# A change to a kernel

A Trainium2 kernel in raw Bass. Each change is traced through the code before it is run; then its result is given, and at the end why.

## The inputs

From the reference program:

~~~python
D_MODEL = 1024
BATCH = 1
SEQ = 512
DEPTH = 1
MIX_WIDTH = D_MODEL
ATTN_WIDTH = D_MODEL // 2
GDN_WIDTH = MIX_WIDTH - ATTN_WIDTH
DIFF_HEAD_DIM = 128
DIFF_QK_DIM = DIFF_HEAD_DIM // 2
DIFF_HEADS = ATTN_WIDTH // DIFF_HEAD_DIM
ATTN_BLOCK = 128
GDN_HEAD_DIM = 128
GDN_HEADS = GDN_WIDTH // GDN_HEAD_DIM
CONV_WIDTH = 4
GDN_CHUNK = 64
IN_COLS = 3 * ATTN_WIDTH + 4 * GDN_WIDTH + 2 * GDN_HEADS
N_KEYS = 128
N_EXPERTS = N_KEYS * N_KEYS
PEER_HEADS = 8
PEER_TOPK = 16
PEER_KEY_DIM = 256
PEER_HALF = PEER_KEY_DIM // 2
PEER_BLOCK = 128
MOD_CHUNKS = 6
NORM_EPS = 1e-6
NEG_INF = -1e30
kernel_name = "hymba_diffattn_gdn_peer_layer"
_drawn_inputs = setup_inputs
def setup_inputs(seed: int = 0) -> dict:
    key = jax.random.key(seed)
    ks = jax.random.split(key, 24)
    D = D_MODEL
    def nrm(k, shape, scale):
        return jax.random.normal(k, shape, jnp.float32) * scale
    dt = jnp.exp(jax.random.uniform(ks[10], (DEPTH, GDN_HEADS), jnp.float32,
                                    minval=math.log(1e-3), maxval=math.log(1e-1)))
    return {
        "x": nrm(ks[0], (BATCH, SEQ, D), 1.0),
        "c": nrm(ks[1], (BATCH, D), 1.0),
        "w_mod": nrm(ks[2], (DEPTH, D, MOD_CHUNKS * D), 0.5 * D ** -0.5),
        "b_mod": nrm(ks[3], (DEPTH, MOD_CHUNKS * D), 0.01),
        "pre_mix_gain": 1.0 + nrm(ks[4], (DEPTH, D), 0.02),
        "post_mix_gain": 1.0 + nrm(ks[5], (DEPTH, D), 0.02),
        "pre_ffn_gain": 1.0 + nrm(ks[6], (DEPTH, D), 0.02),
        "post_ffn_gain": 1.0 + nrm(ks[7], (DEPTH, D), 0.02),
        "w_in": nrm(ks[8], (DEPTH, D, IN_COLS), D ** -0.5),
        "conv_w": nrm(ks[9], (DEPTH, CONV_WIDTH, 3 * GDN_WIDTH), CONV_WIDTH ** -0.5),
        "a_log": jnp.log(jax.random.uniform(ks[11], (DEPTH, GDN_HEADS), jnp.float32,
                                             minval=1.0, maxval=16.0)),
        "dt_bias": dt + jnp.log(-jnp.expm1(-dt)),
        "lambda_q1": nrm(ks[12], (DEPTH, DIFF_QK_DIM), 0.1),
        "lambda_k1": nrm(ks[13], (DEPTH, DIFF_QK_DIM), 0.1),
        "lambda_q2": nrm(ks[14], (DEPTH, DIFF_QK_DIM), 0.1),
        "lambda_k2": nrm(ks[15], (DEPTH, DIFF_QK_DIM), 0.1),
        "attn_norm_gain": 1.0 + nrm(ks[16], (DEPTH, DIFF_HEAD_DIM), 0.02),
        "gdn_norm_gain": 1.0 + nrm(ks[17], (DEPTH, GDN_HEAD_DIM), 0.02),
        "w_out": nrm(ks[18], (DEPTH, MIX_WIDTH, D), MIX_WIDTH ** -0.5),
        "w_query": nrm(ks[19], (DEPTH, D, PEER_HEADS * PEER_KEY_DIM), D ** -0.5),
        "sub_keys": nrm(ks[20], (DEPTH, PEER_HEADS, 2, N_KEYS, PEER_HALF), PEER_HALF ** -0.5),
        "expert_down": nrm(ks[21], (DEPTH, N_EXPERTS, D), D ** -0.5),
        "expert_up": nrm(ks[22], (DEPTH, N_EXPERTS, D), D ** -0.5),
    }
def setup_inputs(seed=0):
    import zlib
    import numpy as np
    out = dict(_drawn_inputs(seed))
    spreads = {}
    factors = {'post_ffn_gain': 8.0, 'lambda_q2': 4.591, 'gdn_norm_gain': 3.018}
    for name, (base, spread) in spreads.items():
        noise = np.random.default_rng([zlib.crc32(name.encode()), seed]).standard_normal(out[name].shape)
        drawn = base * np.exp(spread * noise) if base else spread * noise
        out[name] = __import__('jax').numpy.asarray(drawn.astype(out[name].dtype))
    for name, factor in factors.items():
        out[name] = (out[name] * factor).astype(out[name].dtype)
    return out
~~~

## The kernel

This version passes the check below. Parts that the changes do not touch are left out, as marked.

~~~python
import math
from contextlib import ExitStack
import concourse.bass as bass
from concourse import mybir
F32 = mybir.dt.float32
F32R = mybir.dt.float32r
BF16 = mybir.dt.bfloat16
I32 = mybir.dt.int32
U32 = mybir.dt.uint32
ALU = mybir.AluOpType
ACT = mybir.ActivationFunctionType
AX_X = mybir.AxisListType.X
P = 128
D = 1024
SEQ = 512
KD = D // P
NB = SEQ // P
H = 4
HD = 128
QK = 64
CH = 128
NCH = SEQ // CH
CJ = 64
EPS = 1e-6
NEG = -1e30
LOWEST = -3.4e38
LAMBDA_INIT = 0.8 - 0.6 * math.exp(0.0)
PH = 8
TOPK = 16
N_TILES = 128
T_VA, T_Z, T_KQ, T_GDN, T_OUT, T_QUERY = 0, 4, 8, 16, 28, 36
SLOT0 = T_KQ + 2
N_MOD = 48
T_DOWN = 52
T_UP = T_DOWN + N_TILES
T_ALL = T_UP + N_TILES
RAW = 4
SPLIT = 2
AHEAD = RAW + 2
WSLOT = 4
BEST = [9 + 24 * b for b in range(NB)]
NG = NB - 1
TD = NG * P
ROWS = 8
PICKS = PH * TOPK
APICK = 8
MGROUP = 32
DOWN_BANK = (6, 7, 4, 5)
GATE_TILE = 116
# ... lines 50 to 55 stand in the diff
def mod_order(m):
    half, r = divmod(m, 24)
    return (3 * half + r % 2, r // 2) if r < 16 else (3 * half + 2, r - 16)
def build(nc, x, c, mod_tiles, mod_bias_col, gain_cols, in_tiles,
          ba_w, conv_col, a_log, dt_bias, lambdas, head_gain_cols, out_tiles, query_tiles, keys_t,
          expert_tiles, out):
    act_dram = nc.dram_tensor("act_scratch", (N_TILES, P, SEQ), F32).ap()
    gate_flat = nc.dram_tensor("gate_scratch", (CELLS + NG * P * PICKS,), F32).ap()
    gate_dram = gate_flat[0:CELLS].rearrange("(n p t) -> n p t", n=N_TILES, p=P)
    x1_dram = nc.dram_tensor("x1_scratch", (NB, P, D), F32).ap()
    with ExitStack() as ctx:
        def sem(name):
            return ctx.enter_context(nc.semaphore(name))
        cursor = [17408]
        def at(name, shape, dt, offset=None):
            size = 2 if dt == BF16 else 4
            for n in shape[1:]:
                size *= n
            offset = cursor[0] if offset is None else offset
            cursor[0] = offset + (size + 31) // 32 * 32
            assert cursor[0] <= 229344, (name, cursor[0])
            return nc.alloc_sbuf_tensor_at(name, shape, dt, offset=offset)
        ident = at("ident", [P, P], F32)
        acol = at("acol", [P, 2, KD], F32)
        bcol = at("bcol", [P, 2, KD], F32)
        gaincol = at("gaincol", [P, 4, KD], F32)
        modbcol = at("modbcol", [P, 6, KD], F32)
        small = at("small", [P, 64], F32)
        iota16 = at("iota16", [P, TOPK], BF16)
        iotaN = at("iotaN", [P, P], F32)
        gate_m_at = cursor[0]
        gate_m = at("gate_m", [P, D], F32)
        gate_f = at("gate_f", [P, D], F32)
        raw = at("raw", [P, RAW, D], F32)
        whi = at("whi", [P, SPLIT, D], F32R)
        wlo = at("wlo", [P, SPLIT, D], F32R)
        acts = cursor[0]
        act_hi = at("act_hi", [P, KD, SEQ], F32R)
        act_lo = at("act_lo", [P, KD, SEQ], F32R)
        phase = cursor[0]
        xn = at("xn", [P, NB, D], F32)
        kbeg = at("kbeg", [P, NB, 512], F32, phase)
        kdec = at("kdec", [P, NB, 512], F32)
        modx = at("modx", [P, 4, D], F32, phase)
        l2r = at("l2r", [P, 8, SEQ], F32, phase)
        modr = at("modr", [P, 8, D], F32)
        cursor[0] -= 4 * D * 4
        onat = at("onat", [P, NB, D], F32, cursor[0] - 4 * D * 4)
        xs2 = at("xs2", [P, NB, D], F32, cursor[0] - 4 * D * 4)
        kq = cursor[0]
        kaT = at("kaT", [P, H, SEQ], F32)
        qaT = at("qaT", [P, H, SEQ], F32)
        osq = at("osq", [P, NB * D], F32, kq)
        va_at = cursor[0]
        va = at("va", [P, NB, 512], F32)
        zs = at("zs", [P, NB, 512], F32)
        k_at = cursor[0] + 4 * SEQ * 4
        qkvT = at("qkvT", [P, 12, SEQ], F32)
        u = at("u", [P, NB, 512], F32, cursor[0] - 4 * SEQ * 4)
        t_base = cursor[0]
        Tm = at("Tm", [P, NB, 512], F32)
        TT = at("TT", [P, NB, 512], F32)
        PM = at("PM", [P, NB, 512], F32)
        after_t = cursor[0]
        bias = at("bias", [P, 2, 512], F32, t_base)
        pr = at("pr", [P, 2, 2, 512], F32)
        pT = at("pT", [P, 2, 512], F32)
        rel = at("rel", [P, 512], F32)
        negm = at("negm", [P, 512], F32)
        wk = at("wk", [P, 4, 512], F32, t_base + 2 * 512 * 4)
        vbeta = at("vbeta", [P, NB, 512], F32, after_t)
        c_row = at("c_row", [P, D], F32, after_t + D * 4)
        masks = at("masks", [P, 10, P], F32)
        state = at("state", [P, 512], F32)
        vnew = at("vnew", [P, 512], F32)
        ones = at("ones", [P, P], F32, cursor[0] - 512 * 4)
        mrow = at("mrow", [P, 576], F32, cursor[0] + 3 * P * 4)
        gsm = at("gsm", [P, 288], F32)
        baw = at("baw", [P, KD, 8], F32)
        modcol = at("modcol", [P, 6, KD], F32)
# ... lines 136 to 193 left out
        aout = at("aout", [P, 2, SEQ], F32)
# ... lines 195 to 334 left out
        s_act = sem("gelu_done")
        s_ast = [sem(f"act_stored{i}") for i in range(2)]
# ... lines 337 to 370 left out
        def _(sp):
            dq = sp.dma_start
            dq(c_row[:], c.partition_broadcast(P)).then_inc(s_crow, 16)
            for b in range(NB):
                dq(xn[:, b, :], x[b]).then_inc(s_x, 16)
            for dst, src in [(gaincol[:], gain_cols), (modbcol[:], mod_bias_col), (baw[:], ba_w)]:
                dq(dst, src).then_inc(s_c, 16)
            def load_mod(m):
                if m == 16:
                    sp.wait_ge(s_xT, KD)
                if 8 <= m < 16:
                    sp.wait_ge(s_modu, m - 7)
                if 20 <= m < 24:
                    sp.wait_ge(s_modu, m - 3)
                if m == 24:
                    sp.wait_ge(s_av, H * NB)
                if 26 <= m < 40:
                    sp.wait_ge(s_uw, NB)
                if 32 <= m < 40:
                    sp.wait_ge(s_modu, m - 7)
                dst, landed, _ = mod_slot(m)
                dq(dst, mod_tiles[m]).then_inc(landed, 16)
            def load_raw(n, src):
                if n >= RAW:
                    sp.wait_ge(s_lo, n - RAW + 1)
                dq(raw[:, n % RAW, :], src).then_inc(s_raw[n % RAW], 16)
            for m in range(16):
                load_mod(m)
                if m % 4 == 3:
                    for n in (m // 2 - 1, m // 2):
                        load_raw(n, in_tiles[4 * (n % 2) + n // 2])
            for dst, src in [(mrow[:, 0:48], conv_col),
                             (hgain, head_gain_cols),
                             (alog4, a_log.partition_broadcast(P)),
                             (dt4, dt_bias.partition_broadcast(P)),
                             (lam_in, lambdas.partition_broadcast(P))]:
                dq(dst, src).then_inc(s_hc, 16)
            for n in range(T_KQ, T_OUT):
                for m in range(2 * n, min(2 * n + 2, 24)):
                    load_mod(m)
                load_raw(n, in_tiles[n])
            for n in range(4):
                load_raw(T_OUT + n, out_tiles[n])
            gate_cells = gate_flat[0:CELLS].rearrange("(p q) -> p q", p=P)
            sp.wait_ge(s_zm, 1)
            for q in range(TD * P // (NB * SEQ)):
                dq(gate_cells[:, q * NB * SEQ:(q + 1) * NB * SEQ], zeros[:]).then_inc(s_zst, 16)
            for m in range(24, 32):
                load_mod(m)
            for n in range(4, 8):
                load_raw(T_OUT + n, out_tiles[n])
                for m in range(2 * n + 24, 2 * n + 26):
                    load_mod(m)
            sp.wait_ge(s_on, NB)
            for b in range(NB):
                dq(xn[:, b, :], x[b]).then_inc(s_xr, 16)
            for n in range(4):
                load_raw(T_QUERY + n, query_tiles[n])
            for b in range(NB):
                sp.wait_ge(s_x1[b], 1)
                dq(x1_dram[b], xn[:, b, :]).then_inc(s_x1o, 16)
            sp.wait_ge(s_hlo, 2 * KD)
            sp.wait_ge(s_x1o, 16 * NB)
            dq(keys[:], keys_t).then_inc(s_key, 16)
            for n in range(4, 16):
                load_raw(T_QUERY + n, query_tiles[n])
            for n in range(AHEAD):
                load_raw(T_DOWN + n, expert_tiles[n])
            def down_tiles(t0, count):
                with sp.Fori(0, count // 4) as i:
                    for j in range(4):
                        t = i * 4 + (t0 + j)
                        sp.wait_ge(s_act, t + 1)
                        dq(act_dram[t], aout[:, j % 2, :]).then_inc(s_ast[j % 2], 16)
                        sp.wait_ge(s_lo, t + (T_DOWN + AHEAD - RAW + 1))
                        slot = (T_DOWN + AHEAD + j) % RAW
                        dq(raw[:, slot, :], expert_tiles[t + AHEAD]).then_inc(s_raw[slot], 16)
            def gates_in(t, j):
                dq(a_in[:, j, :], act_dram[t, :, 0:TD]).then_inc(s_ain[j], 16)
                dq(g_in[:, j, :], gate_dram[t]).then_inc(s_gin[j], 16)
            down_tiles(0, 8)
            for m in range(40, N_MOD):
                load_mod(m)
            down_tiles(8, N_TILES - 12)
            sp.wait_ge(s_idx, 1)
            for r in range(2):
                sp.wait_ge(s_sct[r], 8 * PICKS * NG)
            for r in range(2):
                sp.wait_ge(s_ast[r], 16 * 4)
            for r in range(RAW):
                gates_in(r, r)
            down_tiles(N_TILES - 4, 4)
            for r in range(2):
                sp.wait_ge(s_ast[r], 16 * (N_TILES // 2))
            def up_tile(t, j, raw_more, gates_more):
                slot = (T_UP + AHEAD + j) % RAW
                if raw_more:
                    sp.wait_ge(s_lo, t + (T_UP + AHEAD - RAW + 1))
                    dq(raw[:, slot, :], expert_tiles[t + (N_TILES + AHEAD)]).then_inc(s_raw[slot], 16)
                if gates_more:
                    sp.wait_ge(s_cf, t + RAW)
                    gates_in(t + 2 * RAW - 1, (j + RAW - 1) % RAW)
            for r in range(RAW - 1):
                sp.wait_ge(s_cf, r + 1)
                gates_in(r + RAW, r)
            with sp.Fori(0, N_TILES // 4 - 2) as i:
                for j in range(4):
                    up_tile(i * 4 + j, j, True, True)
            for b in range(NB):
                dq(x1[:, b, :], x1_dram[b]).then_inc(s_x1l, 16)
            for t in range(N_TILES - 8, N_TILES):
                up_tile(t, t % 4, t + AHEAD < N_TILES, t + 2 * RAW - 1 < N_TILES)
            for b in FINISH:
                for half in range(2):
                    if b == FINISH[-1] or half == 0:
                        sp.wait_ge(s_yo[b], half + 1)
                    if b == FINISH[-1]:
                        w = slice(half * 512, (half + 1) * 512)
                        dq(out[b][:, w], yo[:, b, w]).then_inc(s_out, 16)
                    elif half == 0:
                        dq(out[b], yo[:, b, :]).then_inc(s_out, 16)
            sp.wait_ge(s_out, 16 * (NB + 1))
        @block.gpsimd
        def _(pool):
            g = nc.gpsimd
            g.memset(ident[:], 0.0)
            g.memset(ones[:], 1.0)
            g.memset(small[:, 0:1], EPS)
            g.iota(xij[:, 0, :], pattern=[[0, P]], base=0, channel_multiplier=1)
            g.iota(xij[:, 1, :], pattern=[[1, P]], base=0, channel_multiplier=0)
            g.iota(rel[:], pattern=[[-1, 512]], base=384, channel_multiplier=1,
                   allow_small_or_imprecise_dtypes=True)
            g.iota(iota16[:], pattern=[[1, TOPK]], base=0, channel_multiplier=0,
                   allow_small_or_imprecise_dtypes=True)
            g.iota(iotaN[:], pattern=[[1, P]], base=0, channel_multiplier=0,
                   allow_small_or_imprecise_dtypes=True)
            g.iota(tokcol, pattern=[[P, NB]], base=0, channel_multiplier=1,
                   allow_small_or_imprecise_dtypes=True)
            g.drain()
            g.affine_select(out=ident[:], in_=ident[:], compare_op=ALU.not_equal, fill=1.0, base=0,
                            pattern=[[-1, P]], channel_multiplier=1).then_inc(s_pool, 1)
            def lo(n, j):
                pool.wait_ge(s_hi, n + 1)
                g.tensor_tensor(wlo[:, j % SPLIT, :], raw[:, j % RAW, :],
                                whi[:, j % SPLIT, :].bitcast(F32), ALU.subtract).then_inc(s_lo, 1)
            def lows(t0, t1):
                with pool.Fori(0, (t1 - t0) // RAW) as i:
                    for j in range(RAW):
                        lo(i * RAW + (t0 + j), t0 + j)
            def by_head(ap):
                return ap.rearrange("p (h n) -> p h n", h=H)
            pool.wait_ge(s_lo, T_KQ)
            lows(T_KQ, T_OUT)
            pool.wait_ge(s_sc, H * NB)
            g.memset(zeros[:], 0.0).then_inc(s_zm, 1)
            pool.wait_ge(s_kg, 2 * NB)
            for t in range(NB):
                q = qkvT[:, 0:H, t * P:(t + 1) * P]
                last = g.tensor_tensor(q, q, by_head(egT[:, t, :]), ALU.mult)
            last.then_inc(s_qg, 1)
            pool.wait_ge(s_uw, NB)
            for c in range(NCH - 1):
                pool.wait_ge(s_st, c + 1)
                g.tensor_tensor(by_head(carried), by_head(state[:]),
                                g_last[:, 4 * c:4 * c + 4].unsqueeze(2).to_broadcast([P, H, P]),
                                ALU.mult).then_inc(s_car, 1)
                if c == 1:
                    pool.wait_ge(s_ams, 2)
                for b in {1: (0,), 2: (1, 2, 3)}.get(c, ()):
                    o = by_head(onat[:, b, 0:512])
                    g.tensor_tensor(o, o, o_ms[:, 8 * b:8 * b + 4].unsqueeze(2).to_broadcast([P, H, P]),
                                    ALU.mult).then_inc(s_ona, 1)
            lows(T_OUT, T_QUERY)
            pool.wait_ge(s_xr, 16 * NB)
            for b in (0, 2):
                pool.wait_ge(s_yg, b // 2 + 1)
                g.tensor_tensor(xn[:, b, :], xn[:, b, :], xs2[:, b, :], ALU.add).then_inc(s_x1[b], 1)
            lows(T_QUERY, T_DOWN)
            for n in range(T_DOWN, T_DOWN + 2):
                pool.wait_ge(s_hi, n + 1)
                g.tensor_tensor(wlo4[:, n % WSLOT, :], raw[:, n % RAW, :],
                                whi4[:, n % WSLOT, :].bitcast(F32), ALU.subtract).then_inc(s_lo, 1)
            act_cells = act_dram.rearrange("n p s -> (n p s)").unsqueeze(1)
            expert_rows = expert_tiles.rearrange("n p d -> (n p) d")
            gate_cells = gate_flat.unsqueeze(1)
            pool.wait_ge(s_zst, 16 * TD * P // (NB * SEQ))
            for b in range(NG):
                for k in range(PICKS):
                    if k % MGROUP == 0:
                        pool.wait_ge(s_mrg, (b * PICKS + k) // MGROUP + 1)
# ... lines 561 to 566 stand in the diff
                        in_=merged[:, b, k:k + 1], in_offset=None).then_inc(s_sct[q % 2], 16)
            def gather_acts(q):
                if q >= 2:
                    pool.wait_ge(s_csp, q - 1)
                for k in range(q * APICK, (q + 1) * APICK):
                    g.indirect_dma_start(
                        out=asp[:, k:k + 1], out_offset=None, in_=act_cells,
                        in_offset=bass.IndirectOffsetOnAxis(ap=idx_act[:, k:k + 1], axis=0)
                    ).then_inc(s_asp[q % 2], 16)
            def gather_rows(q):
                for k in range(q * APICK, (q + 1) * APICK):
                    if k >= ROWS:
                        pool.wait_ge(s_axpy, k - ROWS + 1)
                    g.indirect_dma_start(
                        out=rows[:, k % ROWS, :], out_offset=None, in_=expert_rows,
                        in_offset=bass.IndirectOffsetOnAxis(ap=idx_row[:, k:k + 1], axis=0)
                    ).then_inc(s_rowl[k % ROWS // 2], 16)
            pool.wait_ge(s_idx, 1)
            gather_rows(0)
            for r in range(2):
                pool.wait_ge(s_ast[r], 16 * (N_TILES // 2))
            gather_acts(0)
            for q in range(1, PICKS // APICK):
                gather_acts(q)
                gather_rows(q)
        @block.scalar
        def _(act):
            sc = nc.scalar
            def hi(n):
                raw_wait(act, n)
                if n >= T_DOWN:
                    sc.copy(whi4[:, n % WSLOT, :], raw[:, n % RAW, :]).then_inc(s_hi, 1)
                    return
                if n >= SPLIT:
                    act.wait_ge(s_used, n - SPLIT + 1)
                sc.copy(whi[:, n % SPLIT, :], raw[:, n % RAW, :]).then_inc(s_hi, 1)
            act.wait_ge(s_crow, 16)
            sc.activation(gate_f[:], c_row[:], ACT.Silu).then_inc(s_cc, 1)
            act.wait_ge(s_pool, 1)
            sc.activation(rx[:, 0:1], eps_t, ACT.Sqrt)
            act.wait_ge(s_x, 16 * NB)
            for b in range(2):
                sc.activation(qkvT[:, 0:2, :], xn[:, b, :].rearrange("p (a n) -> p a n", a=2),
                              ACT.Square, accum_out=ssq[:, b:b + 1]).then_inc(s_ssq, 1)
                act.wait_ge(s_ssq, b + 1)
            act.wait_ge(s_xsd, 2)
            sc.activation(rstd, ssq, ACT.Sqrt, scale=1.0 / D, bias=eps_t).then_inc(s_rt, 1)
            act.wait_ge(s_rst, 1)
            for b in range(2):
                last = sc.mul(xn[:, b, :], xn[:, b, :], rstd[:, b:b + 1])
            last.then_inc(s_xs, 1)
            def x_copied(k):
                act.wait_ge(s_xT, k + 1)
                sc.copy(qkvT[:, k, :], bank[k][:]).then_inc(s_xcp, 1)
            def h_made(k):
                act.wait_ge(s_cols, k // 2 + 1)
                if k >= 4:
                    act.wait_ge(s_hlo, k - 3)
                if k < 2:
                    act.wait_ge(s_xT, k + 1)
                else:
                    act.wait_ge(s_xcp, k - 1)
                sc.activation(wk[:, k % 4, :], bank[k][:] if k < 2 else qkvT[:, k, :], ACT.Identity,
                              bias=bcol[:, 0, k:k + 1], scale=acol[:, 0, k:k + 1]).then_inc(s_hf, 1)
                act.wait_ge(s_hf, k + 1)
                sc.copy(act_hi[:, k, :], wk[:, k % 4, :]).then_inc(s_hhi, 1)
            hi(0)
            x_copied(2)
            x_copied(3)
            act.wait_ge(s_c, 16 * 3)
            act.wait_ge(s_xij, 1)
            h_made(0)
            h_made(1)
            hi(1)
            for k in range(4, KD):
                x_copied(k)
            sc.copy(baw_hi[:], baw[:]).then_inc(s_bas, 1)
            hi(2)
            h_made(2)
            h_made(3)
# ... lines 647 to 816 left out
            def y_square(b, half):
                return sc.activation(osq[:, (2 * b + half) * 512:(2 * b + half + 1) * 512],
                                     bank[4 * half + b][:], ACT.Square,
                                     accum_out=ssq2[:, 2 * b + half:2 * b + half + 1])
            for n in range(T_OUT + 4, T_OUT + 6):
                hi(n)
            for b in range(NB):
                y_square(b, 0)
            for n in range(T_OUT + 6, T_QUERY):
                hi(n)
            for b in range(NB + 1):
                if b < NB:
                    if b < NB - 1:
                        act.wait_ge(s_yb, b + 1)
                    else:
                        act.wait_ge(s_used, T_QUERY)
                    y_square(b, 1).then_inc(s_yq, 1)
                if b >= 1:
                    act.wait_ge(s_ym, b)
                    sc.activation(rstd[:, b - 1:b], rstd[:, b - 1:b], ACT.Sqrt).then_inc(s_yr, 1)
            def x1_square(b):
                act.wait_ge(s_x1[b], 1)
                sc.activation(osq[:, b * D:(b + 1) * D], xn[:, b, :], ACT.Square,
                              accum_out=ssq[:, b:b + 1]).then_inc(s_ssq, 1)
            def x1_sqrt(pair):
                act.wait_ge(s_msq, 1 + pair)
                r = rx[:, 2 * pair:2 * pair + 2]
                sc.activation(r, r, ACT.Sqrt).then_inc(s_rt, 1)
            def x1_scale(b):
                act.wait_ge(s_rx, b // 2 + 1)
                sc.mul(xs2[:, b, :], xn[:, b, :], rx[:, b:b + 1]).then_inc(s_xs, 1)
            x1_square(0)
            x1_square(1)
            hi(T_QUERY)
            x1_square(2)
            x1_sqrt(0)
            x1_square(3)
            x1_sqrt(1)
            x1_scale(2)
            hi(T_QUERY + 1)
            shifted(1, hfl2)
            for n in range(16):
                act.wait_ge(s_used, T_QUERY + n + 1)
                if n >= 2:
                    act.wait_ge(s_qs, n - 1)
                sc.copy(qTs[:, n % 2, :], bank[n % 4][:]).then_inc(s_qT, 1)
                hi(T_QUERY + n + 2)
            def hi_of_down(i, j, t0):
                n = T_DOWN + 3 + t0 + j
                act.wait_ge(s_raw[n % RAW], i * 16 + 16 * (n // RAW + 1))
                sc.copy(whi4[:, n % WSLOT, :], raw[:, n % RAW, :]).then_inc(s_hi, 1)
            def gelu_of(i, j, t0, guarded=True):
                act.wait_ge(s_used, i * 4 + (T_DOWN + t0 + j + 1))
                if guarded:
                    act.wait_ge(s_ast[j % 2], i * 32 + 16 * ((t0 + j) // 2))
                sc.activation(aout[:, j % 2, :], bank[DOWN_BANK[j]][:], ACT.Gelu).then_inc(s_act, 1)
            def down_tiles(t0, count):
                with act.Fori(0, count // 4) as i:
                    for j in range(4):
                        hi_of_down(i, j, t0)
                        gelu_of(i, j, t0)
            def picked_exp(b):
                act.wait_ge(s_best, b + 1)
                sc.activation(pick[:, 2, :], best[:].rearrange("p h k -> p (h k)"),
                              ACT.Exp).then_inc(s_gexp, 1)
            hi(T_DOWN + 2)
            for j in range(4):
                hi_of_down(0, j, 0)
                gelu_of(0, j, 0, j >= 2)
            at_tile = 4
            for b in range(NB):
                down_tiles(at_tile, BEST[b] - 1 - at_tile)
                at_tile = BEST[b] - 1
                picked_exp(b)
            down_tiles(at_tile, GATE_TILE - at_tile)
            gate_copy(1)
            down_tiles(GATE_TILE, N_TILES - 4 - GATE_TILE)
            def round_coef(t, j):
                act.wait_ge(s_cf, t + 1)
                sc.copy(chi[:, j % WSLOT, :], coef[:, j % WSLOT, :]).then_inc(s_chi, 1)
            for j in range(4):
                hi_of_down(0, j, N_TILES - 4)
                gelu_of(0, j, N_TILES - 4)
                if j >= 1:
                    round_coef(j - 1, j - 1)
            def up_ahead(t, i, j, more):
                if more:
                    act.wait_ge(s_used, t + T_UP)
                    round_coef(t + 3, j + 3)
                    n = T_UP + 3 + j
                    act.wait_ge(s_raw[n % RAW], i * 16 + 16 * (n // RAW + 1))
                    sc.copy(whi4[:, n % WSLOT, :], raw[:, n % RAW, :]).then_inc(s_hi, 1)
            with act.Fori(0, N_TILES // 4 - 1) as i:
                for j in range(4):
                    up_ahead(i * 4 + j, i, j, True)
            up_ahead(N_TILES - 4, N_TILES // 4 - 1, 0, True)
            def out_square(b, half):
                w = slice(half * 512, (half + 1) * 512)
                return sc.activation(yo[:, b, w], ysp[:, w] if b == NG else bank[2 * b + half][:],
                                     ACT.Square, accum_out=ssq2[:, 2 * b + half:2 * b + half + 1])
            for n, b in enumerate(FINISH):
                for half in range(2):
                    if b < NG:
                        act.wait_ge(s_yb, NB - 1 + 2 * b + half + 1)
                    elif half == 0:
                        act.wait_ge(s_axpy, PICKS)
                    last = out_square(b, half)
                last.then_inc(s_yq, 1)
                act.wait_ge(s_ym, NB + n + 1)
                sc.activation(rstd[:, b:b + 1], rstd[:, b:b + 1], ACT.Sqrt).then_inc(s_yr, 1)
        @block.tensor
        def _(pe):
            mm = nc.tensor.matmul
            def split_wait(n):
                pe.wait_ge(s_lo, n + 1)
            def column_tile(slot, out_bank, h_low=None, whi=whi, wlo=wlo):
                for k in range(KD):
                    if h_low is not None:
                        pe.wait_ge(s_hlo, h_low + k + 1)
                    w = slice(k * P, (k + 1) * P)
                    mm(out_bank[:], whi[:, slot, w], act_hi[:, k, :], start=(k == 0), stop=False)
                    mm(out_bank[:], whi[:, slot, w], act_lo[:, k, :], start=False, stop=False)
                    last = mm(out_bank[:], wlo[:, slot, w], act_hi[:, k, :], start=False,
                              stop=(k == KD - 1))
                last.then_inc(s_used, 1)
            def natural_tile(slot, q, banks, block_done=None):
                for b in range(NB):
                    for kk in range(2):
                        k = 2 * q + kk
                        w = slice(kk * 512, (kk + 1) * 512)
                        a = slice(b * P, (b + 1) * P)
                        mm(banks[b][:], act_hi[:, k, a], whi[:, slot, w], start=(k == 0), stop=False)
                        mm(banks[b][:], act_hi[:, k, a], wlo[:, slot, w], start=False, stop=False)
                        last = mm(banks[b][:], act_lo[:, k, a], whi[:, slot, w], start=False,
                                  stop=(k == KD - 1))
                    if block_done is not None and b < NB - 1:
                        last.then_inc(block_done, 1)
                last.then_inc(s_used, 1)
            pe.wait_ge(s_pool, 1)
            pe.wait_ge(s_ssq, 1)
            for _ in range(WARM):
                mm(bank[0][:, 0:P], ident[:], ident[:], start=True, stop=True)
            pe.wait_ge(s_xs, 1)
            pe.wait_ge(s_xsd, 3)
            for k in range(KD):
                for b in range(NB):
                    last = nc.tensor.transpose(bank[k][:, b * P:(b + 1) * P],
                                               xn[:, b, k * P:(k + 1) * P], ident[:])
                last.then_inc(s_xT, 1)
            for n in range(T_KQ):
                split_wait(n)
                pe.wait_ge(s_hlo, n // 2 * 2 + 2)
                if n < 2:
                    pe.wait_ge(s_xcp, (2, 6)[n])
                natural_tile(n % SPLIT, n // 2, bank[4:8] if n % 2 else bank[0:4])
            pe.wait_ge(s_nat, NB)
            pe.wait_ge(s_bas, 2)
            for k in range(KD):
                mm(bank[2][0:8, :], baw_hi[:, k, :], act_hi[:, k, :], start=(k == 0), stop=False)
                mm(bank[2][0:8, :], baw_hi[:, k, :], act_lo[:, k, :], start=False, stop=False)
                last = mm(bank[2][0:8, :], baw_lo[:, k, :], act_hi[:, k, :], start=False,
                          stop=(k == KD - 1))
            last.then_inc(s_baT, 1)
            for n in range(T_KQ, SLOT0):
                split_wait(n)
                column_tile(n % SPLIT, bank[n % 2])
            pe.wait_ge(s_bac, 1)
            for b in range(NB):
# ... lines 985 to 1267 left out
            def down_tile(i, j, free):
                t = i * 4 + j
                pe.wait_ge(s_lo, t + (T_DOWN + 1))
                if free:
                    pe.wait_ge(s_act, t - 3)
# ... lines 1273 to 1282 left out
            with pe.Fori(GATE_TILE // 4 - 1, N_TILES // 4) as i:
# ... lines 1284 to 1296 left out
            def up_tile(t, j, start):
                pe.wait_ge(s_lo, t + (T_UP + 1))
                pe.wait_ge(s_clo, t + 1)
                for b in range(NG):
                    if start and b == 2:
                        pe.wait_ge(s_act, N_TILES)
# ... lines 1303 to 1307 left out
            with pe.Fori(1, N_TILES // 4 - 1) as i:
                for j in range(4):
                    up_tile(i * 4 + j, j, False)
            for t in range(N_TILES - 4, N_TILES - LAST):
                up_tile(t, t % 4, False)
            for b in range(NG):
                for half in range(2):
                    for t in range(N_TILES - LAST, N_TILES):
# ... lines 1316 to 1318 left out
                        last = up_half(t, b, half, False, t == N_TILES - 1)
                    last.then_inc(s_yb, 1)
        @block.vector
        def _(dve):
# ... lines 1323 to 1702 left out
            split = [T_DOWN + 2]
# ... lines 1704 to 1743 left out
            def sparse_picks():
                ts(idx_row[:], esp[:], float(N_TILES * P), None, ALU.add)
                ts(idx_act[:], esp[:], float(SEQ), tokcol[:, NG:NB], ALU.mult, ALU.add)
                v.tensor_copy(gsp[:], pick[:, 2, :]).then_inc(s_idx, 1)
            def merge(b):
                for k in range(0, PICKS, 8):
# ... lines 1750 to 1754 left out
                stt(out=spare[:], in0=spare[:], scalar=float(CELLS + b * P * (PICKS - 1)), in1=cell[:],
# ... lines 1756 to 1763 left out
                for k in range(PICKS):
# ... lines 1765 to 1772 left out
            def retrieve(b):
# ... lines 1774 to 1788 left out
                assert split[0] == T_DOWN + BEST[b] + 1, (b, split[0] - T_DOWN)
# ... lines 1790 to 1828 left out
            dve.wait_ge(s_lo, T_DOWN + 2)
# ... lines 1830 to 1865 left out
            for t in range(N_TILES - 3):
                clo_of(t + 3)
                while added < min(PICKS, (t - 4) * 11 // 10):
# ... lines 1869 to 1871 left out
                if t + 5 < N_TILES:
                    coef_of(t + 5)
            while added < PICKS:
# ... lines 1875 to 1896 left out
def kernel(**inputs):
# ... lines 1898 to 1915 left out
    down = a["expert_down"][0].reshape(N_TILES, P, KD, P).transpose(0, 3, 2, 1).reshape(N_TILES, P, D)
    up = a["expert_up"][0].reshape(N_TILES, P, D)
    arrays = {
# ... lines 1919 to 1936 left out
        "expert_tiles": np.concatenate([down, up]),
# ... lines 1938 to 1948 left out
~~~

## The check

Each version is built for the chip and then run in the instruction-level simulator with its race detector on. The run must end, and the outputs must be finite and agree with the reference within bounds. A version can fail by a data race, a semaphore race, a deadlock, NaN or inf, wrong values, a read of memory that it has not written, or a refusal by the build. The simulator fills memory that was never written with NaN and refuses most reads of bytes that still belong to an earlier tile.

## Change 1, to the kernel above

~~~diff
--- before.py
+++ after.py
@@ -50,6 +50,8 @@
 GATE_BANK = (6, 0)
 CELLS = N_TILES * P * TD
 SGROUP = 8
+PER_TILE = 3
+FIRST_PACED = 14
 LAST = 2
 WARM = 10
 FINISH = (3, 0, 1, 2)
@@ -561,6 +563,9 @@
                     q = (b * PICKS + k) // SGROUP
                     if k % SGROUP == 0 and q >= 2:
                         pool.wait_ge(s_sct[q % 2], 16 * SGROUP * (q // 2))
+                    pace = FIRST_PACED + (b * PICKS + k) // PER_TILE
+                    if (b * PICKS + k) % PER_TILE == 0 and pace <= N_TILES:
+                        pool.wait_ge(s_act, pace)
                     g.indirect_dma_start(
                         out=gate_cells,
                         out_offset=bass.IndirectOffsetOnAxis(ap=idx_cell[:, b, k:k + 1], axis=0),
~~~

### Trace

1. Hunk 1 adds the constants `PER_TILE = 3` and `FIRST_PACED = 14`. Hunk 2, in the GpSimd scatter loop, adds `pace = FIRST_PACED + (b * PICKS + k) // PER_TILE` and, at every third pick while `pace <= N_TILES`, `pool.wait_ge(s_act, pace)` before the scatter DMA. It touches semaphore `s_act` as a new waiter; no buffer, bank, shape or index changes.

2. Values of the new wait. `NG` is 3 and `PICKS` is 8 * 16 = 128, so the loop numbers its scatters x = 0 to 383.
   - x = 0 waits for `s_act` >= 14, and x = 3 for 15.
   - A middle trip, x = 192, waits for 14 + 64 = 78.
   - x = 336 waits for 126, x = 339 for 127, x = 342 for 128.
   - x = 345 gives 129, above `N_TILES`, so x = 345 to 383 are unpaced, but they stand behind the earlier waits on the same queue.

3. Who raises `s_act`? The `.then_inc(s_act, 1)` in `gelu_of`, once per down tile, on ScalarE. It is cumulative: `sp.wait_ge(s_act, t + 1)` and `pe.wait_ge(s_act, N_TILES)` use absolute counts. Every increment comes from one in-order engine, so value v means gelu of tiles 0 to v - 1 is done. No ambiguity of increments arises from one more waiter. The final value is 128, so 127 and 128 are numerically reachable.

4. Can gelu reach those counts while the scatters are held? The guard is `act.wait_ge(s_ast[j % 2], i * 32 + 16 * ((t0 + j) // 2))`. In the last group i = 0 and t0 = 124:
   - j = 0 needs `s_ast[0]` >= 16 * 62, the stores of even tiles 0 to 122.
   - j = 1 needs `s_ast[1]` >= 16 * 62, odd tiles 1 to 123.
   - j = 2 needs `s_ast[0]` >= 16 * 63, which includes the store of tile 124.
   - j = 3 likewise needs the store of tile 125.

5. Where are tiles 124 and 125 stored? On the SP queue, `down_tiles(0, 8)` covers 0 to 7, and `down_tiles(8, N_TILES - 12)` covers 116 tiles, 8 to 123. Then stand `sp.wait_ge(s_idx, 1)` and, for both r, `sp.wait_ge(s_sct[r], 8 * PICKS * NG)`. Only after these and the `gates_in` calls comes `down_tiles(N_TILES - 4, 4)`, which stores 124 to 127.

6. What does the `s_sct` wait demand? 8 * 128 * 3 = 3072. The scatters come in 384 / 8 = 48 groups, 24 per semaphore, each group adding 8 * 16 = 128; 24 * 128 = 3072. So SP waits for every one of the 384 scatters, x = 383 included. The Trainium skill's DMA page says only the full 16 per DMA means the transfer has landed, so no partial count helps.

7. Joining them:
   - GpSimd holds x = 339 until `s_act` >= 127, that is gelu of tile 126.
   - Gelu of tile 126 waits for `s_ast[0]` >= 1008, that is the store of tile 124.
   - That store is on SP behind `s_sct` >= 3072, which needs x = 339 and everything after it.

   The cycle is closed. `s_act` stops at 126, since tiles 124 and 125 pass their guards.

8. Might another queue break the cycle? The act stores are issued only by `dq(act_dram[t], aout[:, j % 2, :])` in SP's `down_tiles`, and `s_sct` is incremented only by the paced scatters among the lines shown. No schedule can reorder them: each wait sits in program order on its own sequencer. Faster scatters cannot help either, because the pace binds to the gelu count and not to time.

9. Remaining places. Could the pool stall earlier? For x up to 336 the pace is at most 126, which the stores of 0 to 123 allow. SP issues those without any wait on the scatters, and its raw loads wait on `s_lo`, which in this phase is raised beyond the pool's two tiles by left-out VectorE lines. The wait `s_mrg` is raised in `merge`, whose body is left out; the diff does not change it. The old `s_sct` group wait precedes the new one and looks only at earlier groups. The later `gather_rows(0)` is behind the whole loop, so it is never reached.

10. Weighing: no memory access is added, so a race or wrong value has no new source. The three-way wait of step 7 among GpSimd, ScalarE and SP holds on every schedule at scatter 339. The forecast is a deadlock near the end of the down tiles.

Verdict before the run: it deadlocks (chance of passing: 3 in 100).

### Result

The version deadlocked.

~~~text
DeadlockException: Deadlock detected!
simulate(): machine quiescent with 7 timeline(s) still parked — deadlock:
  Core 0: ACT waits for DVE, DVE waits for SP, SP waits for PL, PL waits for ACT.
  The program has branches, so an instruction said to be still to come may never run.
  Core 0: ACT is stuck at I-4169 (TensorCopy, kernel.py:901): coef_ready (Sem228) is 0 and must be >= 1. DVE I-9831 (TensorTensor, kernel.py:1843) would add 1, but comes 1 instruction after I-9830, where DVE is stuck; 127 more instructions would add to it.
  Core 0: DVE is stuck at I-9830 (EventSemaphore, just before kernel.py:1843): mod_then_act_landed0 (Sem111) is 112 and must be >= 128. SP I-580 (DMACopy, kernel.py:451) would add 16, but comes 2 instructions after I-578, where SP is stuck; 2 more instructions would add to it.
  Core 0: SP is stuck at I-578 (EventSemaphore, just before kernel.py:451): gate_groups_scattered0 (Sem226) is 2736 and must be >= 3072. PL I-2056 (DMACopy, kernel.py:569) would add 16, but comes 1 instruction after I-2055, where PL is stuck; 20 more instructions would add to it.
  Core 0: PL is stuck at I-2055 (RegisterMove, just before kernel.py:569): gelu_done (Sem218) is 126 and must be >= 127. ACT I-4174 (Activation, kernel.py:877) would add 1, but comes 3 instructions after I-4169, where ACT is stuck; 1 more instruction would add to it.
  ... the rest is left out
~~~

## Trying a fix

PL stands with `s_act` at 126, needing 127: pick 339 has pace 14 + 113 = 127, as step 7 says. SP's 2736 is 171 scatters, 21 groups of 8 plus picks 336 to 338, against 3072 for all 192. ACT, however, is stopped earlier than step 7's guard: in its last four tiles `round_coef(0, 0)` comes after gelu 125 and needs `s_cf` >= 1. DVE needs landing count 128 for it and has 112; that `gates_in` load stands behind SP's scatter wait. The added bound `pace <= N_TILES` sets off the circle. A repair must never let a scatter wait for gelu 126 or 127. Capping the pace at 126 also clears the store guard of tile 126; shifting `FIRST_PACED` alone would let later picks still reach 127.

~~~diff
--- before.py
+++ after.py
@@ -565,5 +565,5 @@
                         pool.wait_ge(s_sct[q % 2], 16 * SGROUP * (q // 2))
                     pace = FIRST_PACED + (b * PICKS + k) // PER_TILE
-                    if (b * PICKS + k) % PER_TILE == 0 and pace <= N_TILES:
+                    if (b * PICKS + k) % PER_TILE == 0 and pace <= N_TILES - 2:
                         pool.wait_ge(s_act, pace)
                     g.indirect_dma_start(
~~~

The last paced pick becomes 336, for count 126, which the failing run reached with pick 339 still unissued. Picks 339 to 383 then need only the old group and merge waits, so `s_sct` can reach 3072, the gate loads follow, and both `s_cf` and the store of tile 124 become possible. No access, buffer or increment changes. The remaining risk is a second fault hidden in the later gathers and up tiles, whose own waits are those of the passing version. Chance of passing: 95 in 100.

The patched version passed the check.

The pass confirms that a cap at 126 lets the scatters finish; the patched version was not run on a chip. It cures the fault and gives up only the paces of picks 339 and 342. "A repair must never let a scatter wait for gelu 126 or 127" is too strong: moving both `round_coef` and the late stores could free gelu 126 (it also rests on the left-out VectorE lines). "`FIRST_PACED` alone would let later picks still reach 127" fails at 129, where no pick is paced.

## Why change 1 failed

A scatter may wait only for an increment that needs neither its own completion nor that of a scatter behind it. Here the last such count is `s_act` = 126: ScalarE's `round_coef(0, 0)` and SP's store of tile 124 both stand before gelu 126 and behind all the scatters. Before the change the same SP and ScalarE order was safe, because no scatter waited on `s_act`.

A chip would likely hang too (not run): the waits are real semaphore waits in each queue's program order, and the Trainium skill's page on hangs lists unsatisfiable semaphore waits as a cause.

The trace in hindsight. The forecast was right. Step 7 was the deciding step and stops `s_act` correctly at 126, but blocks gelu 126 on `s_ast[0]` >= 1008. That cycle is real in the code, yet ScalarE parks earlier, at `round_coef(0, 0)`, printed between the gelus of 125 and 126 and passed over in step 4, so the "three-way wait" of step 10 is a four-way one with VectorE in the message. Step 8 is false in "only by the paced scatters": the unpaced scatters 345 to 383, 39 of them, raise `s_sct` too; the conclusion survives. The counts 339, 127, 3072 and 1008 recount correctly. The result settles step 9's doubt: the pool did not stall before scatter 339. The patched version's pass fits both cycles, since a cap at 126 opens each of them.

To carry over. When a wait is added to pace one queue by another's progress count, take its highest targets and follow everything the counting queue must pass first, including unrelated waits between its increments, back to any wait for the completion of the work that is held or stands behind it.
